# A change to a kernel

A Trainium2 kernel in raw Bass. Each change is traced through the code before it is run; then its result is given, and at the end why.

## The inputs

From the reference program:

~~~python
D_MODEL = 2048
BATCH = 1
SEQ = 256
DEPTH = 1
HEAD_DIM = 128
N_SB_HEADS = 8
N_NSA_HEADS = 8
N_NSA_KV = 2
NSA_GROUP = N_NSA_HEADS // N_NSA_KV
SB_WIDTH = N_SB_HEADS * HEAD_DIM
NSA_WIDTH = N_NSA_HEADS * HEAD_DIM
KV_WIDTH = N_NSA_KV * HEAD_DIM
MIX_WIDTH = SB_WIDTH + NSA_WIDTH
N_GATES = 3 * N_NSA_HEADS
IN_SPLITS = (SB_WIDTH, SB_WIDTH, SB_WIDTH, NSA_WIDTH, KV_WIDTH, KV_WIDTH, KV_WIDTH, KV_WIDTH, KV_WIDTH, KV_WIDTH, N_GATES)
IN_COLS = sum(IN_SPLITS)
Q_BLOCK = 128
CMP_BLOCK = 32
CMP_STRIDE = 16
CMP_HIDDEN = 256
SEL_BLOCK = 64
N_SELECT = 16
SEL_Q_CHUNK = 32
WINDOW = 512
N_BUCKETS = 32
MAX_DISTANCE = 128
PEER_HEADS = 8
PEER_N_KEYS = 128
PEER_N_EXPERTS = PEER_N_KEYS * PEER_N_KEYS
PEER_D_KEY = 256
PEER_TOPK = 16
PEER_TOKEN_CHUNK = 128
EPS = 1e-6
NEG = -1e30
BIG = 1e30
kernel_name = 'hybrid_sb_nsa_peer_layer'
_drawn_inputs = setup_inputs
def setup_inputs(seed: int = 0) -> dict:
    key = jax.random.key(seed)
    ks = jax.random.split(key, 19)
    f32 = jnp.float32
    L = DEPTH
    def nrm(k, shape, scale):
        return jax.random.normal(k, shape, f32) * scale
    def gain(k, shape):
        return 1.0 + 0.02 * jax.random.normal(k, shape, f32)
    return {
        'x': nrm(ks[0], (BATCH, SEQ, D_MODEL), 1.0),
        'norm1_g': gain(ks[1], (L, D_MODEL)),
        'w_in': nrm(ks[2], (L, D_MODEL, IN_COLS), D_MODEL ** -0.5),
        'cmp_pe': nrm(ks[3], (L, CMP_BLOCK, HEAD_DIM), 0.2),
        'cmp_k_w1': nrm(ks[4], (L, CMP_BLOCK * HEAD_DIM, CMP_HIDDEN), (CMP_BLOCK * HEAD_DIM) ** -0.5),
        'cmp_k_w2': nrm(ks[5], (L, CMP_HIDDEN, HEAD_DIM), CMP_HIDDEN ** -0.5),
        'cmp_v_w1': nrm(ks[6], (L, CMP_BLOCK * HEAD_DIM, CMP_HIDDEN), (CMP_BLOCK * HEAD_DIM) ** -0.5),
        'cmp_v_w2': nrm(ks[7], (L, CMP_HIDDEN, HEAD_DIM), CMP_HIDDEN ** -0.5),
        'q_norm_g': gain(ks[8], (L, HEAD_DIM)),
        'k_norm_g': gain(ks[9], (L, HEAD_DIM)),
        'rel_bias_table': nrm(ks[10], (N_BUCKETS, N_NSA_HEADS), 0.5),
        'sb_out_g': gain(ks[11], (L, SB_WIDTH)),
        'nsa_out_g': gain(ks[12], (L, NSA_WIDTH)),
        'w_out': nrm(ks[13], (L, MIX_WIDTH, D_MODEL), MIX_WIDTH ** -0.5),
        'norm2_g': gain(ks[14], (L, D_MODEL)),
        'peer_w_query': nrm(ks[15], (L, D_MODEL, PEER_HEADS * PEER_D_KEY), D_MODEL ** -0.5),
        'peer_sub_keys': nrm(ks[16], (L, PEER_HEADS, 2, PEER_N_KEYS, PEER_D_KEY // 2), (PEER_D_KEY // 2) ** -0.5),
        'peer_expert_u': nrm(ks[17], (L, PEER_N_EXPERTS, D_MODEL), D_MODEL ** -0.5),
        'peer_expert_v': nrm(ks[18], (L, PEER_N_EXPERTS, D_MODEL), 0.5),
    }
def setup_inputs(seed=0):
    import zlib
    import numpy as np
    out = dict(_drawn_inputs(seed))
    spreads = {}
    factors = {'q_norm_g': 3.388,
     'k_norm_g': 3.317,
     'sb_out_g': 28.928,
     'nsa_out_g': 29.453,
     'norm2_g': 16.037}
    for name, (base, spread) in spreads.items():
        noise = np.random.default_rng([zlib.crc32(name.encode()), seed]).standard_normal(out[name].shape)
        drawn = base * np.exp(spread * noise) if base else spread * noise
        out[name] = jnp.asarray(drawn.astype(out[name].dtype))
    for name, factor in factors.items():
        out[name] = (out[name] * factor).astype(out[name].dtype)
    return out
~~~

## The kernel

This version passes the check below. Parts that the changes do not touch are left out, as marked.

~~~python
from contextlib import ExitStack
import numpy as np
import concourse.bass as bass
from concourse import mybir
ALU = mybir.AluOpType
ACT = mybir.ActivationFunctionType
F32 = mybir.dt.float32
F32R = mybir.dt.float32r
U32 = mybir.dt.uint32
AX_X = mybir.AxisListType.X
P = 128
T = 256
D = 2048
TT = T // P
KC = D // P
# ... lines 16 to 26 left out
NKEYS = 128
TOPK = 16
HP = 2 * NH
NE = NKEYS * NKEYS
# ... lines 31 to 35 left out
RAW = 4
SPLIT = 2
STEP = 1024
CHUNK = 512
W_IN_CHUNKS = COL_GATE // CHUNK
STEPS_PER_CHUNK = D * CHUNK // P // STEP
TAIL_STEPS = 2
TAIL_K = KC // TAIL_STEPS
W_CHUNKS = D // CHUNK
# ... lines 45 to 71 left out
BIG = 128 * T
# ... lines 73 to 78 left out
HEADS = TT * NH
# ... lines 80 to 93 left out
LAST_STEPS = 1
PICKS = HEADS * TOPK
def place_of(n):
    return n // NH, n % NH
def parts_at(n, k):
    if n == 0:
        return [p for p in (2 * (k - 4), 2 * (k - 4) + 1) if 0 <= p < 10]
    return [k] if k < 10 else []
# ... lines 102 to 114 stand in the diff
GROUPS = P // GROUP_TOKENS
TURN_0, GROUP_0, GROUP_EVERY, TURN_1 = 133, 140, 3, 246
DENSE_PLACES, DENSE_EARLY = 4, 1
SEAM_HOT = 3
SEAM = sorted([(i, "dve", i) for i in range(GROUPS) if i % 3] + [(i + 2, "pe", i) for i in range(GROUPS) if i % 2])
SEAM_V = {(e, i): V_BESIDE + n for n, (_, e, i) in enumerate(SEAM)}
# ... lines 121 to 126 stand in the diff
    return (m - EARLY_ROWS) % RING if m < U_WIDE else NARROW[(m - U_WIDE) % len(NARROW)]
def before_in_place(m):
    return max((f for f in range(m) if u_place(f) == u_place(m)), default=-1)
def uses_of_place(m):
    return sum(u_place(f) == u_place(m) for f in range(m + 1))
def v_place(k):
    return k % V_FIRST_PLACES if k < V_BESIDE else (k - V_BESIDE) % V_PLACES
def v_before(k):
# ... lines 135 to 137 left out
def v_until(m):
    return max(0, m - V_FROM + 1) // 4
def v_at(m):
    return range(v_until(m - 1), v_until(m))
def group_at(m):
    i, rest = divmod(m - GROUP_0, GROUP_EVERY)
    return i if rest == 0 and 0 <= i < GROUPS else None
def v_on_pe(k):
    return k < V_BESIDE or (k < V_AFTER and SEAM[k - V_BESIDE][1] == "pe")
def pe_adds(k):
    return sum(v_on_pe(f) for f in range(k))
def dve_adds(k):
    return k - pe_adds(k)
def used_count(n):
    return USED_ORDER.index(n) + 1 if n < QUERY_CYCLED else n + 1
# ... lines 153 to 159 left out
def layer(nc, x, norm1_g, w_in, cmp_pe, cmp_k_w1, cmp_k_w2, cmp_v_w1, cmp_v_w2, q_norm_g, k_norm_g,
          rel_bias_table, sb_out_g, nsa_out_g, w_out, norm2_g, peer_w_query, peer_sub_keys,
          peer_expert_u, peer_expert_v, onehot, out):
    with ExitStack() as ctx:
        at_sbuf = {}
        def sb(name, shape, dt=F32):
            at_sbuf[name] = (nc.sbuf_base + 31) // 32 * 32
            return ctx.enter_context(nc.sbuf_tensor(name, shape, dt))
        sems = {}
        def sem(name):
            if name not in sems:
                sems[name] = ctx.enter_context(nc.semaphore(name))
            return sems[name]
        bias_dram = nc.dram_tensor("bias_dram", [NH, SHIFTS, BIAS_W + 1], F32, kind="Internal").ap()
        big = sb("big", [P, BIG])
# ... lines 175 to 177 left out
        assert at_sbuf["split_lo"] == at_sbuf["split_hi"] + 4 * SPLIT * STEP
        spare = nc.alloc_sbuf_tensor_at("spare", [P, RAW, STEP], F32, offset=at_sbuf["split_hi"])
        ht = sb("ht", [P, KC, 2 * T], F32R)
        more_rows = nc.alloc_sbuf_tensor_at("more_rows", [P, OLD_HT, D], F32, offset=at_sbuf["ht"])
# ... lines 182 to 184 left out
        pick_row = sb("pick_row", [P, PICKS], U32)
        pick_exp = sb("pick_exp", [P, PICKS])
        pick_dot = sb("pick_dot", [P, PICKS])
        pick_keys = sb("pick_keys", [P, 2, PICKS])
        picks_t = sb("picks_t", [P, 3, P])
        pick_act = sb("pick_act", [P, PICKS])
        pick_w = sb("pick_w", [P, PICKS])
# ... lines 192 to 195 left out
        psf = ps[:, :, :].rearrange("p b n -> p (b n)")
        at = [0]
        def tiny(n):
            at[0] += n
            assert at[0] <= 320
# ... lines 201 to 220 left out
        at_big = [0]
        def part(n, at=None):
            a = at_big[0] if at is None else at
            at_big[0] = a + n
            assert a + n <= BIG
            return big[:, a:a + n]
        X = part(TT * D).rearrange("p (t d) -> p t d", t=TT)
        A_PROJ = TT * D
        PROJ = part(TT * IN_COLS).rearrange("p (t n) -> p t n", t=TT)
        MIX = part(TT * D).rearrange("p (t d) -> p t d", t=TT)
        A_XN = A_PROJ + TT * IN_COLS + TT * D
        XN = part(TT * D).rearrange("p (t d) -> p t d", t=TT)
# ... lines 233 to 240 left out
        A_QT = at_big[0]
# ... lines 242 to 245 left out
        neg_tri, neg_ones, before = part(P), part(P), part(P)
        cmp_p = KVC.rearrange("p b g n -> p (b g n)")[:, 0:16 * NC]
        SQ = big[:, A_QT:A_QT + 2048]
        SQK = big[:, A_QT + 2048:A_QT + 3072]
        gain_rows = MIX[:, 0, 1536:1536 + P]
        HG = big[:, A_XN:A_XN + CMP_HIDDEN]
        HGT = big[:, A_XN + 512:A_XN + 768].rearrange("p (f n) -> p f n", f=2)
        KCV = big[:, A_XN + 768:A_XN + 1280].rearrange("p (v g n) -> p v g n", v=2, g=NG)
        KCT = big[:, A_XN + 1280:A_XN + 1312].rearrange("p (g n) -> p g n", g=NG)
        KSQ = big[:, A_XN + 1312:A_XN + 1568].rearrange("p (g n) -> p g n", g=NG)
        GATES_T = big[0:N_GATES, A_XN + 1312:A_XN + 1568]
# ... lines 257 to 263 left out
        PQT = part(HP * T, A_PROJ).rearrange("p (w n) -> p w n", w=HP)
# ... lines 265 to 267 left out
        gain_row2 = part(D)
        ring = [part(D) for _ in range(2)]
        ring_rest = part(STEP)
        assert at_big[0] <= A_XN
        ring += [more_rows[:, i, :] for i in range(OLD_HT)]
        ring += [key_rows, gain_row2]
        head_s = part(2 * NKEYS, A_XN + TT * D).rearrange("p (s n) -> p s n", s=2)
# ... lines 275 to 281 left out
        head_ab = part(2 * TOPK).bitcast(U32).rearrange("p (s k) -> p s k", s=2)
        head_abf = part(2 * TOPK).rearrange("p (s k) -> p s k", s=2)
        A_X1T = BIG - KC * T - RAW * STEP
        assert at_big[0] <= A_X1T
        x1t = part(KC * T, A_X1T).rearrange("p (k n) -> p k n", k=KC)
        ahead = part(RAW * STEP).rearrange("p (s n) -> p s n", s=RAW)
        assert at_sbuf["raw"] == at_sbuf["big"] + 4 * BIG and at_sbuf["split_hi"] == at_sbuf["raw"] + 4 * RAW * STEP
        dense0 = nc.alloc_sbuf_tensor_at("dense0", [P, NKEYS, P], F32, offset=at_sbuf["big"] + 4 * A_X1T)
        dense1 = part(NKEYS * P, A_PROJ).rearrange("p (a t) -> p a t", a=NKEYS)
# ... lines 291 to 296 stand in the diff
        assert at_big[0] <= A_X1T
        v_rows = nc.alloc_sbuf_tensor_at("v_rows", [P, OLD_HT * D], F32, offset=at_sbuf["ht"])
        head_eq = sb("head_eq", [P, 2, TOPK, TOPK])
        x_rows = x.rearrange("b (t p) d -> p (b t) d", p=P)
        out_rows = out.rearrange("b (t p) d -> p (b t) d", p=P)
        win_k = w_in[0].rearrange("(k p) n -> p k n", p=P)
        wout_k = w_out[0].rearrange("(k p) n -> p k n", p=P)
        wq_k = peer_w_query[0].rearrange("(k p) n -> p k n", p=P)
        u_table, v_table = peer_expert_u[0], peer_expert_v[0]
        raw_loaded = [sem(f"raw_loaded{i}") for i in range(RAW)]
        cmp_loaded = {n: sem(f"cmp_loaded_{n}") for n in CMP_PLACES if n[:3] != "raw"}
        hi_done, split_done, split_free = sem("hi_done"), sem("split_done"), sem("split_free")
        acc_free = sem("acc_free")
        cmp_used = sem("cmp_used")
        out_stored = sem("out_stored")
        gathered = [sem(f"gathered{i}") for i in range(RING)]
        v_gathered = [sem(f"v_gathered{i}") for i in range(V_PLACES)]
        dense_loaded = [sem(f"dense_loaded{i}") for i in range(DENSE_PLACES)]
        head_step, dotted, added, pe_added = sem("head_step"), sem("dotted"), sem("added"), sem("pe_added")
        token_made, group_moved, dense_used = sem("token_made"), sem("group_moved"), sem("dense_used")
# ... lines 317 to 322 stand in the diff
            if n < QUERY_CYCLED:
                return "ring" + str(n - QUERY_FIRST)
            i = (n - QUERY_CYCLED) % QUERY_CYCLE
            return ("raw", "spare", "ahead")[i // RAW] + str((0, 2, 1, 3)[i % RAW] if i // RAW == 1 else i % RAW)
        def query_place(n):
            k, i = query_name(n)[:-1], int(query_name(n)[-1])
            if k == "pqt":
                return PQT[:, 4 * i:4 * i + 4, :].rearrange("p w n -> p (w n)")
            if k == "rest":
# ... lines 332 to 340 left out
        def v_row(k):
            o = OLD_HT * D - (v_place(k) + 1) * V_ROW
            return v_rows[:, o:o + V_ROW]
# ... lines 344 to 362 left out
        def score_at(head, s):
            o = head % 2 * 2 * NKEYS + s * NKEYS
            return ps[:, 6 + head % 4 // 2, o:o + NKEYS]
# ... lines 366 to 369 left out
        def _(sp):
# ... lines 371 to 375 left out
            def chunk(src_k, c, signal, first):
                for s in range(STEPS_PER_CHUNK):
                    if first is not None or s >= RAW:
                        sp.wait_ge(signal, (0 if first is None else first) + s - (RAW if first is None else 0) + 1)
                    load(s % RAW, src_k[:, 2 * s:2 * s + 2, bass.ds(c * CHUNK, CHUNK)], (2, CHUNK))
            def load_x(q):
                v = slice(q * CHUNK, (q + 1) * CHUNK)
                sp.dma_start(X[:, :, v], x_rows[:, :, v]).then_inc(sem(f"x_loaded{q}"), 16)
            def load_w(s):
                load(s, win_k[:, 2 * s:2 * s + 2, 0:CHUNK], (2, CHUNK))
# ... lines 386 to 393 left out
            for src, row, n in ((norm2_g[0], G_NORM2, 16), (sb_out_g[0], G_MIX, 8),
                                (nsa_out_g[0], G_MIX + 8, 8), (q_norm_g[0], G_Q, 1), (k_norm_g[0], G_K, 1)):
                sp.dma_start(gain_rows[row:row + n, :], src.rearrange("(a n) -> a n", n=P)).then_inc(sem("gains_loaded"), 16)
# ... lines 397 to 399 left out
            for s in range(RAW, STEPS_PER_CHUNK):
                sp.wait_ge(split_done, SP_IN + s - RAW + 1)
                load(s % RAW, win_k[:, 2 * s:2 * s + 2, 0:CHUNK], (2, CHUNK))
            sp.dma_start(W_TAIL, win_k[:, :, COL_GATE:IN_COLS]).then_inc(sem("tail_loaded"), 16)
            for v, w2 in enumerate((cmp_k_w2, cmp_v_w2)):
# ... lines 405 to 407 left out
            def load_query(n):
                c, q = divmod(n, STEPS_PER_CHUNK)
                if c:
                    src, a = wq_k[:, 2 * q:2 * q + 2, c * CHUNK:(c + 1) * CHUNK], 2
# ... lines 412 to 437 left out
            for s in range(9, CMP_STEPS):
                sp.wait_ge(cmp_used, CMP_PLACES.index(CMP_PLACES[s]) // 2 * 2 + 2)
                load_cmp(s)
            for p, (c, n) in enumerate(OUT_ORDER):
# ... lines 442 to 448 left out
                if p == 9:
                    sp.wait_ge(sem("nsa_out"), 1)
                    sp.dma_start(SK, peer_sub_keys[0].rearrange("h s n d -> n (h s) d")).then_inc(sem("keys_loaded"), 16)
                    sp.dma_start(gain_row2, norm2_g.broadcast_to([P, D])).then_inc(sem("gain_row_loaded"), 16)
# ... lines 453 to 464 left out
            sp.wait_ge(dotted, PICKS)
            for a in range(NKEYS):
                if a == DENSE_EARLY:
                    sp.wait_ge(token_made, TT * P)
                if a >= DENSE_PLACES:
                    sp.wait_ge(dense_used, a - DENSE_PLACES + 1)
                sp.dma_start(dense_rows[:, a % DENSE_PLACES, :], dense_src[:, a, V_ROW:D]).then_inc(dense_loaded[a % DENSE_PLACES], 16)
            for h in range(2):
                v = slice(h * V_ROW // 2, (h + 1) * V_ROW // 2)
                sp.wait_ge(sem("half_added"), h + 1)
                sp.dma_start(out_rows[:, 1, v], X[:, 1, v]).then_inc(out_stored, 16)
            for t in range(TT):
                v = slice(V_ROW + t * CHUNK, D)
                sp.wait_ge(sem("dense_out"), t + 1)
                sp.dma_start(out_rows[:, t, v], X[:, t, v]).then_inc(out_stored, 16)
            sp.wait_ge(out_stored, 16 * 6)
        @block.gpsimd
        def _(pool):
# ... lines 483 to 520 left out
            def v_gather(k):
                f = v_before(k)
                if f < 0:
                    pool.wait_ge(dotted, U_WIDE if v_place(k) < V_FIRST_PLACES else PICKS - len(NARROW) + 4)
                elif v_on_pe(f):
                    pool.wait_ge(pe_added, pe_adds(f) + 1)
                else:
                    pool.wait_ge(added, dve_adds(f) + 1)
# ... lines 529 to 554 left out
        def _(act):
# ... lines 556 to 563 left out
            def hi_steps(uses0, n0, a, b):
                for s in range(a, b):
                    loaded_at(s % RAW, uses0 + (s // RAW + 1))
                    act.wait_ge(split_free, n0 + s + 1)
                    act.activation(split_hi[:, s % SPLIT, :], raw[:, s % RAW, :], ACT.Copy).then_inc(hi_done, 1)
# ... lines 569 to 577 left out
            def scale_rows(n, src, a=0, b=D, r=1):
                act.wait_ge(sem("inverse_rms"), n)
                act.activation(XN[:, 1, a:b], src[:, 1, a:b], ACT.Copy, scale=rstd[:, r:r + 1]).then_inc(sem("rows_normed"), 1)
# ... lines 581 to 587 left out
            act.activation(split_hi[:, 0, 0:CHUNK], raw[:, 0, 0:CHUNK], ACT.Copy).then_inc(sem("first_hi"), 1)
            act.activation(split_hi[:, 0, CHUNK:STEP], raw[:, 0, CHUNK:STEP], ACT.Copy).then_inc(hi_done, 1)
# ... lines 590 to 596 left out
            for h in range(2):
                hi_steps(RAW_IN // RAW, SP_IN, 5 + h, 6 + h)
                v = slice(h * (D // 2), (h + 1) * (D // 2))
                act.activation(XN[:, 1, v], X[:, 1, v], ACT.Square, accum_out=x_sums[:, 1, h:h + 1]).then_inc(sem("x_squares"), 1)
            hi_steps(RAW_IN // RAW, SP_IN, 7, STEPS_PER_CHUNK)
            act.wait_ge(sem("gains_turned"), 1)
            act.activation(gain_cols[:, KC:G_ALL], ps[:, 6, KC:G_ALL], ACT.Copy).then_inc(sem("gains_ready"), 1)
# ... lines 604 to 606 left out
            for n in range(BESIDE_STEPS):
                g = FIRST_BESIDE * STEPS_PER_CHUNK + n
                if n >= SPLIT:
                    loaded(act, g % RAW, RAW_IN + g)
                    act.wait_ge(split_free, SP_IN + g + 1)
                    act.activation(split_hi[:, g % SPLIT, :], raw[:, g % RAW, :], ACT.Copy).then_inc(hi_done, 1)
                b = n // 12
                if n % 12 == 1:
                    act.wait_ge(sem("sb_products"), SB_PRODUCTS * b + SB_TURNED)
                    act.activation(QKT[:, :, 0:T], ps[:, 4:8, 0:T], ACT.Copy, scale=SCALE).then_inc(sem("sb_acts"), 1)
# ... lines 617 to 629 left out
            for s in range(TAIL_STEPS):
                act.wait_ge(split_free, SP_TAIL + s + 1)
                act.activation(split_hi[:, s, 0:TAIL_K * N_GATES], tail_raw[:, s * TAIL_K * N_GATES:(s + 1) * TAIL_K * N_GATES], ACT.Copy).then_inc(hi_done, 1)
            act.wait_ge(split_free, SP_OUT + 2)
            act.activation(GATES_T, ps[0:N_GATES, 2, 0:T], ACT.Copy).then_inc(sem("gates_ready"), 1)
# ... lines 635 to 658 left out
            def round_turned(r):
# ... lines 660 to 662 left out
                act.activation(T2r[:, r % 4, :], ps[:, 2 + r % 2, 0:3 * P], ACT.Copy).then_inc(sem("ns_pt"), 1)
            def slc_out(r):
                act.wait_ge(sem("ns_pv"), r + 1)
                act.wait_ge(sem("ns_coef"), r // 2 + 1)
                for t in range(TT):
                    act.activation(MIX[:, t, 1024 + r * HD:1024 + (r + 1) * HD], ps[:, 4, t * P:(t + 1) * P],
                                   ACT.Copy, scale=round_coef[:, r, t:t + 1]).then_inc(sem("slc_out"), 1)
# ... lines 670 to 676 left out
            act.activation(HGT.rearrange("p f n -> p (f n)"), ps[:, 7, CMP_HIDDEN:2 * CMP_HIDDEN], ACT.Copy).then_inc(sem("cmp_acts"), 1)
            round_exp(0)
            for i in range(ROUNDS + 1):
# ... lines 680 to 688 left out
                if i in (6, 8, 10, 12):
                    j = (i - 6) // 2
                    act.wait_ge(sem("cmp_products"), CMP_P_TURNED + 2 * j)
                    act.activation(PCT[0:NC, 4 * j:4 * j + 4, :].rearrange("p b n -> p (b n)"), ps[0:NC, 7, :], ACT.Copy).then_inc(sem("cmp_acts"), 1)
# ... lines 693 to 697 left out
            scale_rows(6, MIX, D // 2, D, 3)
# ... lines 699 to 702 left out
            def x1_columns(c):
                act.wait_ge(sem("x1_turned1"), c + 1)
                for k in range(4 * c, 4 * c + 4):
                    o = 5 * 512 + k % 4 * P
                    ins = act.activation(x1t[:, k, P:T], psf[:, o:o + P], ACT.Copy, scale=gain_cols[:, G_NORM2 + k:G_NORM2 + k + 1])
                ins.then_inc(sem("x1t_ready1"), 1)
            for p in range(8, len(OUT_ORDER)):
                if p >= 12:
                    hi_out(p)
                if p in (14, 16):
# ... lines 713 to 715 left out
                    act.activation(SKT[:, half * NH:(half + 1) * NH, :].rearrange("p w n -> p (w n)"), psf[:, b * 512:(b + 2) * 512],
                                   ACT.Copy).then_inc(sem("keys_ready"), 1)
            def query_out(c):
                act.wait_ge(query_used, (c + 1) * STEPS_PER_CHUNK)
                act.activation(PQT[:, 4 * c:4 * c + 4, :].rearrange("p w n -> p (w n)"), psf[:, 4 * 512:6 * 512], ACT.Copy).then_inc(sem("pq_ready"), 1)
# ... lines 721 to 730 left out
            def pick_diag(m):
                if m % TOPK == 0 or m >= V_BESIDE:
# ... lines 733 to 736 left out
                act.activation(diag[:, j % DIAGS, :], ident[:, :], ACT.Copy, scale=pick_w[:, m:m + 1]).then_inc(sem("diag_made"), 1)
            for h in range(2):
                act.wait_ge(sem("first_queries"), h + 1)
                act.activation(PQT[:, 2 * h:2 * h + 2, 0:P], ps[:, 2 * h, 0:2 * P].rearrange("p (w n) -> p w n", w=2), ACT.Copy).then_inc(sem("pq_first"), 1)
# ... lines 741 to 743 left out
            act.activation(PQT[:, 0:4, P:T], ps[:, 1, :].rearrange("p (w n) -> p w n", w=4), ACT.Copy).then_inc(sem("pq_first"), 1)
            act.wait_ge(sem("inverse_rms"), 7)
            head_exp(0)
            def picks_here(o, n, scale=1.0):
                act.activation(picks_t[:, o:o + n, :].rearrange("p s n -> p (s n)"), psf[:, TURN_BANK * 512 + o * P:TURN_BANK * 512 + (o + n) * P],
                               ACT.Copy, scale=scale).then_inc(sem("picks_here"), 1)
            def hot_first(i):
# ... lines 751 to 759 left out
                for j in range(GROUP_TOKENS):
                    token = i * GROUP_TOKENS + j
                    v = hot0[:, 0, j, :]
                    act.activation(v, v, ACT.Copy, scale=picks_t[:, 2, token:token + 1]).then_inc(sem("hot_act"), 1)
            def hot_weights(i):
                act.wait_ge(sem("hot_pair"), 2 * i + 1)
                for j in range(GROUP_TOKENS):
                    v = hot1[:, i % SEAM_HOT, 0, j, :]
                    token = i * GROUP_TOKENS + j
                    act.activation(v, v, ACT.Copy, scale=picks_t[:, 2, token:token + 1]).then_inc(sem("hot_act"), 1)
            def group_out(t, i):
                act.wait_ge(token_made, t * P + (i + 1) * GROUP_TOKENS)
                act.activation(dense_w[t][:, :, i * GROUP_TOKENS:(i + 1) * GROUP_TOKENS],
                               ps[:, 3 + i % 2, :].rearrange("p (j a) -> p a j", j=GROUP_TOKENS), ACT.Copy).then_inc(group_moved, 1)
            for m in range(PICKS):
# ... lines 775 to 783 left out
                if m == TURN_0 + 1:
                    act.wait_ge(sem("picks_turned"), 1)
                    picks_here(0, 1, 1.0 / NKEYS)
# ... lines 787 to 789 left out
                if i is not None:
# ... lines 791 to 793 left out
                if m == TURN_1 + 1:
                    group_out(0, GROUPS - 1)
                    act.wait_ge(sem("picks_turned"), 2)
                    picks_here(0, 1, 1.0 / NKEYS)
                    picks_here(1, 1)
                for p in v_at(m):
                    pick_diag(p)
            head_gelu(HEADS - 1)
            act.wait_ge(sem("picks_turned"), 3)
            picks_here(2, 1)
            act.wait_ge(sem("picks_here"), 5)
            for i in range(GROUPS):
                hot_weights(i)
                if i:
                    group_out(1, i - 1)
# ... lines 809 to 817 stand in the diff
            act.wait_ge(sem("dense_copied"), 1)
            act.dma_start(out_rows[:, 1, v], X[:, 1, v]).then_inc(out_stored, 16)
        @block.vector
        def _(dve):
            dve_step = sem("dve_step")
            steps = [0]
            def link(ins):
                steps[0] += 1
                ins.then_inc(dve_step, 1)
# ... lines 827 to 829 left out
            def lo(slot, n, width=STEP):
                dve.wait_ge(hi_done, n + 1)
                dve.tensor_tensor(split_lo[:, slot % SPLIT, 0:width], raw[:, slot, 0:width],
                                  split_hi[:, slot % SPLIT, 0:width].bitcast(F32), ALU.subtract).then_inc(split_done, 1)
# ... lines 834 to 838 left out
            def squares(src, dst, dump=None):
                if dump is None:
                    dump = XN[:, 0, 0:src.shape[1]]
                return dve.tensor_tensor_reduce(dump, src, src, 1.0, 0.0, ALU.mult, ALU.add, dst)
            def scale_rows(src, a=0, b=D, r=0):
                dve.tensor_scalar(XN[:, 0, a:b], src[:, 0, a:b], rstd[:, r:r + 1], None, ALU.mult).then_inc(sem("rows_normed"), 1)
            def turned_lo(use, gain0, k0=0, k1=KC):
                for k in range(k0, k1):
# ... lines 847 to 849 left out
                    dve.scalar_tensor_tensor(out=ht[:, k, T:2 * T], in0=psf[:, o:o + T],
                                             scalar=gain_cols[:, gain0 + k:gain0 + k + 1],
                                             in1=ht[:, k, 0:T].bitcast(F32), op0=ALU.mult,
                                             op1=ALU.subtract).then_inc(sem("ht_lo"), 1)
            def bank_pair(parity, width):
                return ps[:, 2 * parity:2 * parity + 2, 0:width]
            def to_proj(c, parity, n_end):
                dve.wait_ge(split_free, n_end + 2)
                for t in range(TT):
                    ins = dve.tensor_scalar(PROJ[:, t, bass.ds(c * CHUNK, CHUNK)], ps[:, 2 * parity + t, 0:CHUNK], x_rstd[:, t:t + 1],
# ... lines 860 to 863 left out
            for j, signal, made in ((0, sem("first_hi"), sem("first_lo")), (1, hi_done, split_done)):
                v = slice(j * CHUNK, (j + 1) * CHUNK)
                dve.wait_ge(signal, 1)
                dve.tensor_tensor(split_lo[:, 0, v], raw[:, 0, v], split_hi[:, 0, v].bitcast(F32), ALU.subtract).then_inc(made, 1)
# ... lines 868 to 885 left out
            def k_squares():
                for b, col in enumerate((COL_KSLC, COL_KWIN)):
# ... lines 888 to 890 left out
            def nsa_sums(a, b):
                link(dve.tensor_reduce(nssq[:, a:b], big[:, A_QT + a * HD:A_QT + b * HD].rearrange("p (h d) -> p h d", d=HD), AX_X, ALU.add))
# ... lines 893 to 899 left out
            def k_norm():
                dve.wait_ge(sem("inverse_rms"), norms[0])
                for b, col in enumerate((COL_KSLC, COL_KWIN)):
# ... lines 903 to 907 left out
            def blocks():
                pe = gain_cols[:, G_PE:G_ALL].unsqueeze(2).broadcast_to([P, CMP_BLOCK, NC])
                dve.wait_ge(sem("blocks_cleared"), 2)
                for v in range(2):
                    for g in range(NG):
                        src = KVC[:, v, g, :]
                        windows = bass.AP(tensor=src.tensor, offset=src.offset, ap=[list(src.ap[0]), [1, CMP_BLOCK], [CMP_STRIDE, NC]])
# ... lines 915 to 950 left out
            dve.tensor_scalar(x_rstd, ssq[:, 0:TT], 1.0 / D, EPS, ALU.mult, ALU.add).then_inc(sem("mean_square"), 1)
# ... lines 952 to 992 left out
            dve.tensor_copy(KVC.rearrange("p b g n -> p (b g n)"), psf[:, 6 * 512:8 * 512]).then_inc(sem("kvc_ready"), 1)
            for s in range(TAIL_STEPS):
                dve.wait_ge(hi_done, SP_TAIL + s + 1)
                w = TAIL_K * N_GATES
                dve.tensor_tensor(split_lo[:, s, 0:w], tail_raw[:, s * w:(s + 1) * w],
                                  split_hi[:, s, 0:w].bitcast(F32), ALU.subtract).then_inc(split_done, 1)
# ... lines 999 to 1010 left out
            dve.tensor_scalar(rstd[:, 0:TT], ssq[:, 0:TT], 2.0 / D, EPS, ALU.mult, ALU.add).then_inc(sem("mean_square"), 1)
# ... lines 1012 to 1018 left out
            dve.tensor_scalar(KT.rearrange("p b g n -> p (b g n)"), psf[:, 2 * 512:4 * 512], gain_cols[:, G_K:G_K + 1], -SCALE, ALU.mult, ALU.mult).then_inc(sem("k_ready"), 1)
# ... lines 1020 to 1047 left out
            def cmp_step(i):
# ... lines 1049 to 1061 left out
                if i == 3:
# ... lines 1063 to 1070 left out
                    dve.tensor_tensor(cpr, cpr, row_max.unsqueeze(2).broadcast_to([P, 16, NC]), ALU.subtract).then_inc(sem("cmp_vectors"), 1)
# ... lines 1072 to 1104 left out
            dve.tensor_scalar(rstd[:, TT:2 * TT], ssq[:, TT:2 * TT], 2.0 / D, EPS, ALU.mult, ALU.add).then_inc(sem("mean_square"), 1)
# ... lines 1106 to 1111 left out
            def to_x1(c):
                dve.wait_ge(split_free, SP_OUT + OUT_ORDER.index((c, STEPS_PER_CHUNK - 1)) + 1 + 2)
# ... lines 1114 to 1119 left out
            def x1_mean_square(t):
                link(dve.tensor_reduce(ssq[:, t:t + 1], x1_ssq[:, t * W_CHUNKS:(t + 1) * W_CHUNKS], AX_X, ALU.add))
                norms[0] += 1
                dve.tensor_scalar(rstd[:, t:t + 1], ssq[:, t:t + 1], 1.0 / D, EPS, ALU.mult, ALU.add).then_inc(sem("mean_square"), 1)
            def x1_gained(c, t):
                v = slice(c * CHUNK, (c + 1) * CHUNK)
                dve.tensor_tensor(XN[:, t, v], X[:, t, v], gain_row2[:, v], ALU.mult).then_inc(sem("rows_gained"), 1)
# ... lines 1127 to 1241 left out
            def first_keys(v, scores):
# ... lines 1243 to 1248 left out
                step(dve.tensor_scalar(head_topf[:, 0, v], head_topi[:, 0, v], float(NKEYS), None, ALU.mult))
# ... lines 1250 to 1258 left out
            def pick_dot_of(m):
                row = row_here(dve, m)
                dve.tensor_tensor_reduce(row, row, XN[:, place_of(m // TOPK)[0], :], 1.0, 0.0, ALU.mult, ALU.add,
# ... lines 1262 to 1286 left out
            def v_add(k):
                t = place_of(k // TOPK)[0]
                row = v_here(dve, k)
                if dve_adds(k):
                    dve.wait_ge(added, dve_adds(k))
                if k == PICKS - 1:
                    for h in range(2):
                        v = slice(h * V_ROW // 2, (h + 1) * V_ROW // 2)
                        dve.scalar_tensor_tensor(out=X[:, t, v], in0=row[:, v], scalar=pick_w[:, k:k + 1], in1=X[:, t, v],
                                                 op0=ALU.mult, op1=ALU.add).then_inc(sem("half_added"), 1)
                    return
                v = X[:, t, 0:V_ROW]
                dve.scalar_tensor_tensor(out=v, in0=row, scalar=pick_w[:, k:k + 1], in1=v, op0=ALU.mult, op1=ALU.add).then_inc(added, 1)
            def tile_out(n):
                dve.wait_ge(pe_added, pe_adds(PICKS))
                dve.wait_ge(added, n)
                v = X[:, 0, 0:V_ROW]
                dve.tensor_tensor(v, v, psf[:, 0:V_ROW], ALU.add).then_inc(sem("out_ready"), 1)
                dve.wait_ge(sem("out_ready"), 1)
# ... lines 1306 to 1313 left out
            assert first_step[0] == FIRST_READ
# ... lines 1315 to 1324 left out
            dve.tensor_tensor(pick_exp[:, 0:TOPK], head_best, head_best[:, 0:1].broadcast_to([P, TOPK]), ALU.subtract).then_inc(sem("first_exp"), 1)
# ... lines 1326 to 1332 left out
            for m in range(PICKS):
# ... lines 1334 to 1341 left out
                if i is not None:
                    if i == 0:
                        dve.wait_ge(sem("picks_here"), 2)
                    hot_a(i)
            dve.wait_ge(dotted, PICKS)
            dve.wait_ge(sem("picks_here"), 4)
            hot_pair(0)
            weigh(HEADS - 1)
            dve.wait_ge(sem("head_weighted"), HEADS)
            for i in range(1, GROUPS):
# ... lines 1352 to 1358 stand in the diff
            dve.wait_ge(dense_used, NKEYS)
            for t in range(TT):
                v = X[:, t, V_ROW + t * CHUNK:D]
                o = DENSE_AT[t] + t * CHUNK
                dve.tensor_tensor(v, v, psf[:, o:DENSE_AT[t] + V_DENSE], ALU.add).then_inc(sem("dense_out"), 1)
        @block.tensor
        def _(pe):
            def turn_rows(use, normed, k0=0, k1=KC):
                pe.wait_ge(sem("rows_normed"), normed)
                for k in range(k0, k1):
                    for t in range(TT):
                        o = turned_at(use, k) + t * P
                        ins = pe.transpose(psf[:, o:o + P], XN[:, t, k * P:(k + 1) * P], ident[:, :])
                    if k % 2:
                        ins.then_inc(sem("rows_turned"), 1)
            def gemm_step(acc, slot, ks, width, n, halves=False):
                if not halves:
                    pe.wait_ge(split_done, n + 1)
                for j, k in enumerate(ks):
# ... lines 1378 to 1381 left out
                    for t in range(TT):
                        h_h = ht[:, k, t * P:(t + 1) * P]
                        h_l = ht[:, k, T + t * P:T + (t + 1) * P]
# ... lines 1385 to 1390 left out
            def gemm_chunk(ch, parity, n0, use):
                pe.wait_ge(acc_free, ch + 1)
                acc = [ps[:, 2 * parity + t, :] for t in range(TT)]
                for s in range(STEPS_PER_CHUNK):
                    if parity == 0:
                        rows_turned_lo(use, s)
                    gemm_step(acc, s % SPLIT, (2 * s, 2 * s + 1), CHUNK, n0 + s)
# ... lines 1398 to 1401 left out
            def sb_turn(b):
                for h in range(4):
                    for s, col in enumerate((COL_QSB, COL_KSB)):
                        ins = turn_head(4 + h, s * T, col + (4 * b + h) * HD)
                ins.then_inc(sem("sb_products"), 1)
            def sb_scores(b):
                pe.wait_ge(sem("sb_acts"), SB_ACTS * b + SB_Q)
                pe.wait_ge(sem("sb_vectors"), SB_VECTORS * b + SB_K)
                for h in range(4):
                    pe.matmul(ps[:, 4 + h, 0:T], QKT[:, h, T:T + P], QKT[:, h, 0:T], start=True, stop=False, skip_group_check=True)
                    ins = pe.matmul(ps[:, 4 + h, T:T + P], QKT[:, h, T + P:2 * T], QKT[:, h, P:T], start=False, stop=False, skip_group_check=True)
                ins.then_inc(sem("sb_products"), 1)
            def sb_cumsum(b):
                pe.wait_ge(sem("sb_vectors"), SB_VECTORS * b + SB_SOFTPLUS)
                for h in range(4):
                    pe.matmul(ps[:, 4 + h, 0:T], neg_tri[:, :], T2[:, h, 0:T], start=False, stop=False, skip_group_check=True)
                    pe.matmul(ps[:, 4 + h, P:T], neg_ones[:, :], T2[:, h, T:T + P], start=False, stop=False, skip_group_check=True)
                    ins = pe.matmul(ps[:, 4 + h, T:T + P], neg_tri[:, :], T2[:, h, T:T + P], start=False, stop=True, skip_group_check=True)
# ... lines 1420 to 1429 left out
            def compress(a, b):
                if a == 0:
                    pe.wait_ge(sem("blocks_ready"), 2 * NG)
                for s in range(a, b):
# ... lines 1434 to 1438 left out
                    for j in range(CMP_L):
                        l = CMP_L * s + j
                        o = j % 2 * CMP_HIDDEN
                        for v in range(2):
                            ins = pe.matmul(ps[64 * v:64 * v + 64, 7, 0:CMP_HIDDEN], BLK[:, v, l, :],
                                            here[v][:, j // 2, o:o + CMP_HIDDEN],
                                            start=l == 0, stop=l == CMP_BLOCK - 1, skip_group_check=True)
# ... lines 1446 to 1458 left out
            pe.transpose(psf[:, 0:KC], gain_rows[G_NORM1:G_NORM1 + KC, :], ident[0:KC, 0:KC]).then_inc(sem("gain1_turned"), 1)
            def turn_x(q):
                pe.wait_ge(sem(f"x_loaded{q}"), 16)
                for k in range(4 * q, 4 * q + 4):
                    for t in range(TT):
                        o = turned_at(0, k) + t * P
                        ins = pe.transpose(psf[:, o:o + P], X[:, t, k * P:(k + 1) * P], ident[:, :])
# ... lines 1466 to 1643 left out
            def turn_keys(half):
                b = 4 if half else 2
                for w in range(NH):
                    ins = pe.transpose(psf[:, b * 512 + w * P:b * 512 + (w + 1) * P], SK[:, half * NH + w, :], ident[:, :])
                ins.then_inc(sem("keys_turned"), 1)
            def turn_x1(c, t):
# ... lines 1650 to 1655 left out
                for k in range(4 * c, 4 * c + 4):
                    o = (4 + t) * 512 + k % 4 * P
                    ins = pe.transpose(psf[:, o:o + P], X[:, t, k * P:(k + 1) * P], ident[:, :])
                ins.then_inc(sem(f"x1_turned{t}"), 1)
            def out_tile(p, t, js=range(2)):
                c, n = OUT_ORDER[p]
                pe.wait_ge(split_done, SP_OUT + p + 1)
                for j in js:
                    k = 2 * n + j
                    w_h = split_hi[:, p % SPLIT, j * CHUNK:(j + 1) * CHUNK]
                    w_l = split_lo[:, p % SPLIT, j * CHUNK:(j + 1) * CHUNK]
                    h_h = ht[:, k, t * P:(t + 1) * P]
                    h_l = ht[:, k, T + t * P:T + (t + 1) * P]
# ... lines 1669 to 1690 left out
            def first_queries(h, t, bank, k0=0, k1=KC):
                for k in range(k0, k1):
# ... lines 1693 to 1697 left out
                    for w in range(2):
                        o = k % HEAD_K * 2 * HD + w * HD
                        a = (2 * h * t + w) * P
                        ins = pe.matmul(ps[:, bank, a:a + P], query_place(n)[:, o:o + HD], x1t[:, k, t * P:(t + 1) * P],
                                        start=k == 0 and w == 0 and not (t and h), stop=k == KC - 1, skip_group_check=True)
# ... lines 1703 to 1705 left out
            def queries(c, n):
# ... lines 1707 to 1710 left out
                for j in range(2):
                    k = 2 * n + j
                    for w in range(4):
                        o = j * CHUNK + w * HD
                        acc = ps[:, 4 + w // 2, w % 2 * T:(w % 2 + 1) * T]
                        ins = pe.matmul(acc, query_place(m)[:, o:o + HD], x1t[:, k, :], start=k == 0 and w % 2 == 0, stop=k == KC - 1, skip_group_check=True)
# ... lines 1717 to 1732 left out
            def pick_add(k):
                row = v_here(pe, k)
# ... lines 1735 to 1738 left out
                for c in range(0, V_ROW, CHUNK):
                    w = min(CHUNK, V_ROW - c)
                    ins = pe.matmul(psf[:, c:c + w], diag[:, j % DIAGS, :], row[:, c:c + w], start=k == 0, stop=j == pe_adds(PICKS) - 1)
                ins.then_inc(pe_added, 1)
            def turn_picks(t, parts):
                for o in parts:
                    v = slice(t * TILE_PICKS, (t + 1) * TILE_PICKS)
# ... lines 1746 to 1748 left out
            def group(t, i):
                if t * GROUPS + i >= 2:
                    pe.wait_ge(group_moved, t * GROUPS + i - 1)
                if t:
                    pe.wait_ge(sem("hot_pair"), 2 * (i + 1))
                else:
                    pe.wait_ge(sem("hot_act"), 2 * (i + 1) * GROUP_TOKENS)
                for j in range(GROUP_TOKENS):
                    if t:
                        pe.wait_ge(sem("hot_act"), 2 * P + i * GROUP_TOKENS + j + 1)
# ... lines 1759 to 1764 stand in the diff
                    for c in range(0, V_DENSE, CHUNK):
                        o, w = DENSE_AT[t] + c, min(CHUNK, V_DENSE - c)
                        ins = pe.matmul(psf[:, o:o + w], dense_w[t][:, a, :], row[:, c:c + w], start=a == 0, stop=a == NKEYS - 1,
                                        skip_group_check=True)
                ins.then_inc(dense_used, 1)
            def add_x1():
                pe.matmul(ps[:, 6, :], ident[:, :], X[:, 1, V_ROW:V_ROW + CHUNK], start=False, stop=False, skip_group_check=True)
            out_tile(len(OUT_ORDER) - 1, 0).then_inc(sem("last_out"), 1)
# ... lines 1773 to 1792 left out
            for m in range(PICKS):
# ... lines 1794 to 1804 left out
                if i is not None:
# ... lines 1806 to 1813 left out
            for i in range(GROUPS):
# ... lines 1815 to 1817 left out
            pe.wait_ge(group_moved, TT * GROUPS)
            for a in range(NKEYS):
# ... lines 1820 to 1825 left out
def kernel(**inputs):
# ... lines 1827 to 1839 left out
    args.append(nc.dram_tensor("out_0", (1, T, D), _mybir.dt.float32, kind="ExternalOutput").ap())
# ... lines 1841 to 1843 left out
~~~

## The check

Each version is built for the chip and then run in the instruction-level simulator with its race detector on. The run must end, and the outputs must be finite and agree with the reference within bounds. A version can fail by a data race, a semaphore race, a deadlock, NaN or inf, wrong values, a read of memory that it has not written, or a refusal by the build. The simulator fills memory that was never written with NaN and refuses most reads of bytes that still belong to an earlier tile. The race detector takes semaphore waits and drains, with what follows from them, as order. Queue order serves between TensorE's matmuls and transposes, except in the row-tile case below; on another engine it does not order a compute instruction's write after an earlier compute instruction's read, whatever the distance. It also counts as data races, when nothing orders them, two engines on one PSUM bank and 32-partition quadrant, reads included; two matmuls from different row tiles of one tiling mode into one bank and quadrant; and two Pool instructions in which different Q7 cores both read or both write the same 16 partitions, the cores being counted from each operand's start partition. A wait on an engine's compute instruction covers its earlier compute instructions. Most reads of SBUF or PSUM bytes last written under another tensor's name are refused, padding included.

## Change 1, to the kernel above

~~~diff
--- before.py
+++ after.py
@@ -102,13 +102,13 @@
 RING = 8
 EARLY, EARLY_ROWS = 6, 12
 OLD_HT = 4
-U_WIDE = 108
+U_WIDE = 90
 NARROW = (2, 3, 0, 1, 6, 7)
 WEIGHED = 2
-V_ROW = 1152
+V_ROW = 1024
 V_DENSE = D - V_ROW
-V_FROM, V_BESIDE = 112, 36
-V_FIRST_PLACES, V_PLACES = 3, 7
+V_FROM, V_BESIDE = 96, 40
+V_FIRST_PLACES, V_PLACES = 4, 5
 DIAGS = 4
 TILE_PICKS = NH * TOPK
 GROUP_TOKENS = 4
@@ -121,6 +121,12 @@
 V_AFTER = V_BESIDE + len(SEAM)
 TURN_BANK = 5
 DENSE_AT = (4 * 512, 6 * 512)
+HI_PLACES, HI_BEHIND = 3, 4
+SPLIT_BLOCKS = [a for a in range(HI_BEHIND, NKEYS) if a % 5 in (1, 2, 4)]
+SPLIT_AHEAD = 2
+OUT_0_AT = 62
+def split_after(n):
+    return [a for a in SPLIT_BLOCKS if max(0, a - SPLIT_AHEAD) * (PICKS - V_AFTER) // NKEYS == n]
 def u_place(m):
     if m < EARLY_ROWS:
         return RING - EARLY + m % EARLY
@@ -291,6 +297,11 @@
         dense_w = (dense0, dense1)
         dense_rows = part(DENSE_PLACES * V_DENSE).rearrange("p (s n) -> p s n", s=DENSE_PLACES)
         assert A_XN <= at_big[0] - DENSE_PLACES * V_DENSE and at_big[0] <= A_X1T
+        at_rows = at_big[0] - DENSE_PLACES * V_DENSE
+        dense_lo = nc.alloc_sbuf_tensor_at("dense_lo", [P, DENSE_PLACES, V_DENSE], F32R, offset=at_sbuf["big"] + 4 * at_rows)
+        split_w = [nc.alloc_sbuf_tensor_at(f"split_w{t}", [P, NKEYS, P], F32R, offset=at_sbuf["big"] + 4 * (A_PROJ if t else A_X1T)) for t in range(TT)]
+        dense_hi = nc.alloc_sbuf_tensor_at("dense_hi", [P, HI_PLACES, V_DENSE], F32R, offset=at_sbuf["ht"])
+        assert HI_PLACES * V_DENSE + V_PLACES * V_ROW <= OLD_HT * D
         hot0 = ring_rest.rearrange("p (s j n) -> p s j n", s=2, j=GROUP_TOKENS)
         hot_at = at_big[0] - (DENSE_PLACES - DENSE_EARLY) * V_DENSE
         hot1 = part(SEAM_HOT * 2 * GROUP_TOKENS * P, hot_at).rearrange("p (i s j n) -> p i s j n", i=SEAM_HOT, s=2, j=GROUP_TOKENS)
@@ -317,6 +328,7 @@
         query_loaded = {n: sem(f"query_loaded_{n}") for n in
                         [k + str(i) for k in ("ahead", "raw", "spare", "ring") for i in range(RAW)] + ["pqt1", "pqt2", "pqt3", "rest0"]}
         query_used = sem("query_used")
+        dense_high, dense_split = sem("dense_high"), sem("dense_split")
         def query_name(n):
             if n < QUERY_FIRST:
                 return ("ahead0", "ahead1", "ahead2", "ahead3", "pqt1", "pqt2", "pqt3", "rest0")[n]
@@ -809,9 +821,18 @@
                 if ("pe", i) in SEAM_V:
                     pick_diag(SEAM_V["pe", i])
             group_out(1, GROUPS - 1)
-            act.wait_ge(sem("out_ready"), 1)
-            act.wait_ge(added, dve_adds(TILE_PICKS))
-            act.dma_start(out_rows[:, 0, 0:V_ROW], X[:, 0, 0:V_ROW]).then_inc(out_stored, 16)
+            act.wait_ge(group_moved, TT * GROUPS)
+            for r, a in enumerate(SPLIT_BLOCKS):
+                act.wait_ge(dense_loaded[a % DENSE_PLACES], 16 * (a // DENSE_PLACES + 1))
+                act.wait_ge(dense_used, a - HI_BEHIND + 1)
+                act.activation(dense_hi[:, r % HI_PLACES, :], dense_rows[:, a % DENSE_PLACES, :], ACT.Copy).then_inc(dense_high, 1)
+                for t in range(TT):
+                    ins = act.activation(split_w[t][:, a - HI_BEHIND, :], dense_w[t][:, a, :], ACT.Copy)
+                ins.then_inc(dense_high, 1)
+                if a == OUT_0_AT:
+                    act.wait_ge(sem("out_ready"), 1)
+                    act.wait_ge(added, dve_adds(TILE_PICKS))
+                    act.dma_start(out_rows[:, 0, 0:V_ROW], X[:, 0, 0:V_ROW]).then_inc(out_stored, 16)
             act.wait_ge(dense_used, NKEYS)
             v = slice(V_ROW, V_ROW + CHUNK)
             act.activation(X[:, 1, v], ps[:, 6, :], ACT.Copy).then_inc(sem("dense_copied"), 1)
@@ -1352,7 +1373,18 @@
                 hot_pair(i)
                 if ("dve", i) in SEAM_V:
                     v_add(SEAM_V["dve", i])
+            def split_low(a):
+                r = SPLIT_BLOCKS.index(a)
+                dve.wait_ge(dense_high, 2 * r + 1)
+                dve.tensor_tensor(dense_lo[:, a % DENSE_PLACES, :], dense_rows[:, a % DENSE_PLACES, :],
+                                  dense_hi[:, r % HI_PLACES, :].bitcast(F32), ALU.subtract).then_inc(dense_split, 1)
+                dve.wait_ge(dense_high, 2 * r + 2)
+                for t in range(TT):
+                    ins = dve.tensor_tensor(split_w[t][:, a, :], dense_w[t][:, a, :], split_w[t][:, a - HI_BEHIND, :].bitcast(F32), ALU.subtract)
+                ins.then_inc(dense_split, 1)
             for k in range(V_AFTER, PICKS):
+                for a in split_after(k - V_AFTER):
+                    split_low(a)
                 if k == V_AFTER + V_PLACES:
                     tile_out(dve_adds(k))
                 v_add(k)
@@ -1759,6 +1791,19 @@
                     hot = hot1[:, i % SEAM_HOT, :, j, :] if t else hot0[:, :, j, :]
                     pe.matmul(ps[:, 3 + i % 2, j * P:(j + 1) * P], hot[:, 1, :], hot[:, 0, :], start=True, stop=True).then_inc(token_made, 1)
             def dense(a):
+                if a in SPLIT_BLOCKS:
+                    r = SPLIT_BLOCKS.index(a)
+                    pe.wait_ge(dense_split, 2 * r + 2)
+                    hi, low = dense_hi[:, r % HI_PLACES, :], dense_lo[:, a % DENSE_PLACES, :]
+                    for t in range(TT):
+                        w_hi, w_low = split_w[t][:, a - HI_BEHIND, :], split_w[t][:, a, :]
+                        for w, row in ((w_hi, hi), (w_hi, low), (w_low, hi)):
+                            for c in range(0, V_DENSE, CHUNK):
+                                o = DENSE_AT[t] + c
+                                last = a == NKEYS - 1 and w is w_low
+                                ins = pe.matmul(psf[:, o:o + CHUNK], w, row[:, c:c + CHUNK], start=False, stop=last, skip_group_check=True)
+                    ins.then_inc(dense_used, 1)
+                    return
                 pe.wait_ge(dense_loaded[a % DENSE_PLACES], 16 * (a // DENSE_PLACES + 1))
                 row = dense_rows[:, a % DENSE_PLACES, :]
                 for t in range(TT):
~~~

### Trace

1. The diff, hunk by hunk.
- Constants: `U_WIDE` 90, `V_ROW` 1024 (so `V_DENSE` 1024), `V_FROM` 96, `V_BESIDE` 40, `V_FIRST_PLACES` 4, `V_PLACES` 5.
- New `HI_PLACES` 3, `HI_BEHIND` 4, `SPLIT_BLOCKS`, `SPLIT_AHEAD`, `OUT_0_AT`, `split_after`.
- New F32R tensors: `dense_lo` over `dense_rows`, `split_w0` over `dense0`, `split_w1` over `dense1`, `dense_hi` at the start of `ht`, over `v_rows`.
- New semaphores `dense_high`, `dense_split`.
- ScalarE: a loop writes `dense_hi` and `split_w[t][a-4]`; the store of tile 0 moves into it at a == 62.
- VectorE: `split_low` writes `dense_lo` and `split_w[t][a]`, between the `v_add` calls.
- TensorE: `dense(a)` gets a three-product branch into banks 4 to 7.

2. Index sets. `SPLIT_BLOCKS` = 4, 6, 7, 9, 11, 12, 14, ..., 124, 126, 127: 75 blocks. 62 % 5 = 2, so the store is issued and `out_stored` keeps its count; 127 is split, so `stop` is set there. `GROUPS` = 32, `SEAM` has 21 "dve" and 16 "pe" entries, `V_AFTER` = 77, `PICKS - V_AFTER` = 179. `v_until(255)` = 160 // 4 = 40, equal to `V_BESIDE`. `split_after` places a = 4 at n = 2·179//128 = 2, a = 6 at 5, a = 7 at 6, a = 62 at 83, a = 127 at 174; all are below 179, so every block is split once, in order.

3. Space. Both asserts on `ht`: 3·1024 + 5·1024 = 8192 = `OLD_HT * D`, which holds with equality. `v_row(k)` begins at 8192 − (place+1)·1024, so place 4 starts at 3072, where `dense_hi` ends. `dense_rows` grows from 3584 to 4096 floats; `A_X1T` = 32768 − 4096 − 4096 = 24576 and `dense1` ends at 4096 + 16384 = 20480, so `dense_rows` ends at 24576 exactly, and the assert `at_big[0] <= A_X1T` holds. `hot_at` = 21504 and `hot1` takes 3·2·4·128 = 3072 floats, ending at 24576 as well. With `IN_COLS` = 5656, `A_XN` = 4096 + 11312 + 4096 = 19504 ≤ 20480.

4. Does the early load of place 0 hit `XN`? `XN` spans 19504 to 23600, and the first load follows `sp.wait_ge(dotted, PICKS)`, which covers the last dot that reads it. Places 1 to 3 wait for `token_made` at 256, the last reader of `hot1` on TensorE; the writers of `hot1` precede those matmuls through `hot_pair` and `hot_act`.

5. Does `dense_hi` overwrite live ring rows? Floats 0 to 3071 of `ht` are `more_rows[0]` and half of `more_rows[1]`, ring places 2 and 3, both in `NARROW`. The first write (a = 4) waits `dense_used` ≥ 1, which follows load 0, which follows `dotted` = `PICKS`. All dots are done by then.

6. First v places against the ring. Places 0 to 3 cover floats 4096 to 8191, ring places 4 and 5, absent from `NARROW`. Their last use is below m = 90 (place (m−12) % 8: m = 88 gives 4, m = 89 gives 5), and `pool.wait_ge(dotted, U_WIDE)` covers both. Place 4 covers 3072 to 4095, ring place 3 = `NARROW[1]`, last used at m = 91 + 6·27 = 253; the wait is `dotted` ≥ 256 − 6 + 4 = 254, which includes dot 253. Could that wait block Pool? The first pick in place 4 is k = 44, in the seam, after all dots are needed anyway; the order of gathers on Pool is left out.

7. Reuse of `dense_hi`. Slot r % 3 was last read by block r − 3, at most a − 4 (a = 11: block 6; a = 9: block 4; three steps always span 5). `act.wait_ge(dense_used, a - HI_BEHIND + 1)` covers TensorE blocks up to a − 4, and VectorE's read precedes them through `dense_split`. This closes.

8. `split_w[t][:, a-4, :]` written by ScalarE. Its bytes are row a − 4 of `dense_w[t]`, read by `dense(a-4)` either as `dense_w` or as `w_low`; the same `dense_used` wait covers it. If a − 4 is split (a = 11, row 7), ScalarE's own earlier read and VectorE's write of row 7 both precede `dense(7)`. Each row serves as high store for one block only. The read `dense_w[t][:, a, :]` follows `act.wait_ge(group_moved, TT * GROUPS)` and comes before VectorE renames row a, by `dense_high` ≥ 2r + 2. Unsplit blocks read row a under the `dense_w` name before a + 4 overwrites it.

9. `dense_lo`. VectorE reads `dense_rows[a % 4]` and writes the same bytes in one instruction, element for element, after `dense_high` ≥ 2r + 1, which follows ScalarE's load wait and read. The reload a + 4 waits `dense_used` ≥ a + 1 and writes under `dense_rows` again, so ScalarE reads the right name. The Trainium skill does not say whether an in-place write under another name is allowed; it is no read of foreign bytes.

10. Semaphores. `dense_high` and `dense_split` each have one incrementing engine, two per block. The second increment sits on t = 1, and a wait on it covers t = 0. One load per place is in flight, as load a + 4 waits for `dense(a)`.

11. Deadlock? Block a needs ScalarE a, which needs `dense(a-4)` and load a (also `dense(a-4)`), then VectorE `split_low(a)`; no cycle. VectorE reaches `split_low(4)` at n = 2 needing `dense(0)`, whose own waits are on groups and load 0. `tile_out` at n = 5 follows `split_low(6)`, needs `pe_added` = `pe_adds(PICKS)`; if the seam adds sit in the group loop they precede `dense(0)`, but those lines are left out. ScalarE at a = 62 waits `out_ready` and `added` ≥ `dve_adds(128)`; k = 127 is n = 50, before `split_low(62)` at n = 83, so it is met.

12. The moved store reads `X[:, 0, 0:1024]` after both waits, which moved with it. `tile_out` reads banks 0 and 1, apart from banks 4 to 7.

13. PSUM. `V_DENSE` = 1024 fills banks 4, 5 for t = 0 and 6, 7 for t = 1, 512 columns per matmul. `dense(0)` is unsplit and sets `start` in each bank; split blocks accumulate with `start=False`. Bank 4 is read by `group_out` before `pe.wait_ge(group_moved, TT * GROUPS)`. Readers wait `dense_used` ≥ 128; ScalarE takes bank 6, VectorE banks 4, 5 and 7.

14. Operands. F32R outputs from ScalarE Copy and VectorE subtract, and F32R matmul operands on both sides, are SBUF tiles starting at partition 0 with 4-byte-aligned offsets. Every F32R operand is produced by an engine write under its own name. Values: w·v ≈ w_hi·hi + w_hi·low + w_low·hi, dropping only low·low. The F32R tensors alias bytes that a DMA and fp32 writers also fill, but under other names.

15. Weighing. No printed line shows a fault. The riskiest new access is ScalarE's write of `split_w[t][:, a - HI_BEHIND, :]` over a weight row TensorE has just read, closed by `act.wait_ge(dense_used, a - HI_BEHIND + 1)`. The remaining doubt lies in the gather and seam code left out under the new constants, and in the aliased F32R names. The forecast is a pass.

Verdict before the run: it passes the check (chance of passing: 70 in 100).

### Result

The version passed the check.

## Why change 1 passed

A near version read memory that it had not written, or went out of bounds:

~~~text
RuntimeError: Attempt to read data for sbuf tensor both_w_54 (id: 29) accessed memory that's potentially conflicting with
  - big (line 173, 
~~~

From that version to this one (the hunks that bear on the fault; 2 others are left out):

~~~diff
--- before.py
+++ after.py
@@ -300,7 +300,7 @@
         at_rows = at_big[0] - DENSE_PLACES * V_DENSE
         dense_lo = nc.alloc_sbuf_tensor_at("dense_lo", [P, DENSE_PLACES, V_DENSE], F32R, offset=at_sbuf["big"] + 4 * at_rows)
+        split_w = [nc.alloc_sbuf_tensor_at(f"split_w{t}", [P, NKEYS, P], F32R, offset=at_sbuf["big"] + 4 * (A_PROJ if t else A_X1T)) for t in range(TT)]
         dense_hi = nc.alloc_sbuf_tensor_at("dense_hi", [P, HI_PLACES, V_DENSE], F32R, offset=at_sbuf["ht"])
         assert HI_PLACES * V_DENSE + V_PLACES * V_ROW <= OLD_HT * D
-        both_w = nc.alloc_sbuf_tensor_at("both_w", [P, TT, A_X1T - A_PROJ], F32R, offset=at_sbuf["big"] + 4 * A_PROJ)
         hot0 = ring_rest.rearrange("p (s j n) -> p s j n", s=2, j=GROUP_TOKENS)
         hot_at = at_big[0] - (DENSE_PLACES - DENSE_EARLY) * V_DENSE
@@ -829,5 +827,7 @@
                 act.wait_ge(dense_used, a - HI_BEHIND + 1)
                 act.activation(dense_hi[:, r % HI_PLACES, :], dense_rows[:, a % DENSE_PLACES, :], ACT.Copy).then_inc(dense_high, 1)
-                act.activation(w_at(both_w, a - HI_BEHIND), w_at(both_w, a).bitcast(F32), ACT.Copy).then_inc(dense_high, 1)
+                for t in range(TT):
+                    ins = act.activation(split_w[t][:, a - HI_BEHIND, :], dense_w[t][:, a, :], ACT.Copy)
+                ins.then_inc(dense_high, 1)
                 if a == OUT_0_AT:
                     act.wait_ge(sem("out_ready"), 1)
@@ -1380,5 +1380,7 @@
                                   dense_hi[:, r % HI_PLACES, :].bitcast(F32), ALU.subtract).then_inc(dense_split, 1)
                 dve.wait_ge(dense_high, 2 * r + 2)
-                dve.tensor_tensor(w_at(both_w, a), w_at(both_w, a).bitcast(F32), w_at(both_w, a - HI_BEHIND).bitcast(F32), ALU.subtract).then_inc(dense_split, 1)
+                for t in range(TT):
+                    ins = dve.tensor_tensor(split_w[t][:, a, :], dense_w[t][:, a, :], split_w[t][:, a - HI_BEHIND, :].bitcast(F32), ALU.subtract)
+                ins.then_inc(dense_split, 1)
             for k in range(V_AFTER, PICKS):
                 for a in split_after(k - V_AFTER):
~~~

The change lays new F32R tensors over bytes that other names fill, and the check refuses most reads of SBUF bytes last written under another tensor's name. The exposed read is the first one of weight row a, which `group_out` wrote as `dense_w[t]`; for t = 1 that is `dense1`, a part of `big`.

The passing version reads it under the writer's name: `act.activation(split_w[t][:, a - HI_BEHIND, :], dense_w[t][:, a, :], ACT.Copy)`, and `split_low` also takes `dense_w[t][:, a, :]` as its input. A row is read as `split_w[t]` only after ScalarE or VectorE wrote it as `split_w[t]`, ordered by `dense_high` and `dense_split`.

The near version read `w_at(both_w, a).bitcast(F32)` through one tensor placed at `A_PROJ`, covering both tiles. At the first split block, a = 4, nothing had written row 4 as `both_w`; its first half was last written through `big`. The message names that pair, `both_w_54` and `big`. As far as it is printed, it names no instruction; ScalarE's copy is the likely one, since VectorE's read waits on `dense_high` ≥ 2r + 2.

The rule comes from the check and the message. By address, `both_w` reaches the same rows as `dense1` and `dense0`, so the near version likely does no harm on a chip (not run).

The trace in hindsight. Step 8 decided it: the read `dense_w[t][:, a, :]` comes before VectorE renames row a, and unsplit blocks keep the `dense_w` name. Steps 9 and 14 closed the other names. Step 3 speaks of two asserts on `ht` where one is printed; its arithmetic holds.

Step 15 ranked the overwrite of row a − 4 as the riskiest access; the near version broke on the aliased names, which it listed only as a remaining doubt. Steps 6 and 11 rested on left-out gather and seam lines, and step 9 on an in-place write under another name being accepted. The pass settles these for the simulator only.

To carry over. When a change lays a new tensor name over existing bytes to get another dtype, check for each read under the new name that an instruction wrote those bytes under that name first. Rows not yet rewritten are read under the name that wrote them.
